# A change to a kernel

A Trainium2 kernel in Tile. Each change is traced through the code before it is run; then its result is given, and at the end why.

## The inputs

From the reference program:

~~~python
D_MODEL = 2048
BATCH = 1
SEQ = 512
DEPTH = 2
GRID_W = 64
CTX_LEN = 256
D_MLSTM = D_MODEL // 2
N_MLSTM_HEADS = 4
MLSTM_HEAD_DIM = D_MLSTM // N_MLSTM_HEADS
MLSTM_CHUNK = 64
QK_CONV = 3
N_DIR = 2
D_POOL = D_MODEL - D_MLSTM
POOL_WINDOWS = (2, 4, 8, 16)
N_POOL_GROUPS = len(POOL_WINDOWS)
POOL_GROUP_DIM = D_POOL // N_POOL_GROUPS
N_GATE = 2 * N_DIR * N_MLSTM_HEADS
N_IN_EVEN = 5 * D_MLSTM + N_GATE + 2 * D_POOL
EVEN_SPLITS = (D_MLSTM, 2 * D_MLSTM, 3 * D_MLSTM, 4 * D_MLSTM, 5 * D_MLSTM,
               5 * D_MLSTM + N_GATE, 5 * D_MLSTM + N_GATE + D_POOL)
D_SGU = D_MODEL
N_SGU_HEADS = 8
SGU_HEAD_DIM = D_SGU // N_SGU_HEADS
SGU_CHUNK = 128
N_IN_ODD = 3 * D_SGU
N_EVEN = (DEPTH + 1) // 2
N_ODD = DEPTH // 2
DEEPNORM_ALPHA = (2.0 * DEPTH) ** 0.25
DEEPNORM_BETA = (8.0 * DEPTH) ** -0.25
LN_EPS = 1e-5
kernel_name = "hybrid_mlstm_pool_sgu_deepnorm_prefix"
_drawn_inputs = setup_inputs
def setup_inputs(seed: int = 0) -> dict:
    key = jax.random.key(seed)
    ks = jax.random.split(key, 24)
    def nrm(k, shape, s):
        return jax.random.normal(k, shape, jnp.float32) * s
    d = D_MODEL
    fgate_base = jnp.linspace(3.0, 6.0, N_MLSTM_HEADS, dtype=jnp.float32)
    return {
        "x": nrm(ks[0], (BATCH, SEQ, d), 1.0),
        "c": nrm(ks[1], (BATCH, d), 1.0),
        "ctx": nrm(ks[2], (BATCH, CTX_LEN, d), 1.0),
        "c_ctx": nrm(ks[3], (d,), 1.0),
        "ada_w": nrm(ks[4], (DEPTH, d, 3 * d), 0.5 * d ** -0.5),
        "ada_b": nrm(ks[5], (DEPTH, 3 * d), 0.02),
        "post_ln_g": 1.0 + nrm(ks[6], (DEPTH, d), 0.05),
        "post_ln_b": nrm(ks[7], (DEPTH, d), 0.02),
        "w_in_even": nrm(ks[8], (N_EVEN, d, N_IN_EVEN), d ** -0.5),
        "conv_qk": nrm(ks[9], (N_EVEN, QK_CONV, 2 * D_MLSTM), QK_CONV ** -0.5),
        "b_igate": nrm(ks[10], (N_EVEN, N_DIR, N_MLSTM_HEADS), 0.1),
        "b_fgate": fgate_base + nrm(ks[11], (N_EVEN, N_DIR, N_MLSTM_HEADS), 0.1),
        "mh_norm_g": 1.0 + nrm(ks[12], (N_EVEN, D_MLSTM), 0.05),
        "pool_w": nrm(ks[13], (N_EVEN, N_POOL_GROUPS, POOL_GROUP_DIM, POOL_GROUP_DIM), POOL_GROUP_DIM ** -0.5),
        "pool_scale": 1.0 + nrm(ks[14], (N_EVEN, D_POOL), 0.1),
        "w_out_even": nrm(ks[15], (N_EVEN, D_MLSTM + D_POOL, d), DEEPNORM_BETA * (D_MLSTM + D_POOL) ** -0.5),
        "w_in_odd": nrm(ks[16], (N_ODD, d, N_IN_ODD), d ** -0.5),
        "sgu_ln_g": 1.0 + nrm(ks[17], (N_ODD, D_SGU), 0.05),
        "sgu_ln_b": nrm(ks[18], (N_ODD, D_SGU), 0.02),
        "w_sp": nrm(ks[19], (N_ODD, N_SGU_HEADS, SGU_CHUNK, SGU_CHUNK), SGU_CHUNK ** -0.5),
        "b_sp": 1.0 + nrm(ks[20], (N_ODD, N_SGU_HEADS, SGU_CHUNK), 0.1),
        "w_out_odd": nrm(ks[21], (N_ODD, D_SGU, d), DEEPNORM_BETA * D_SGU ** -0.5),
    }
def setup_inputs(seed=0):
    import zlib
    import numpy as np
    out = dict(_drawn_inputs(seed))
    spreads = {}
    factors = {'ctx': 8.0,
     'c_ctx': 5.511,
     'ada_b': 5.491,
     'conv_qk': 127.835,
     'b_igate': 200.0,
     'b_fgate': 3.694,
     'mh_norm_g': 8.0,
     'pool_scale': 8.0,
     'sgu_ln_g': 8.0,
     'sgu_ln_b': 47.264,
     'b_sp': 7.679}
    for name, (base, spread) in spreads.items():
        noise = np.random.default_rng([zlib.crc32(name.encode()), seed]).standard_normal(out[name].shape)
        drawn = base * np.exp(spread * noise) if base else spread * noise
        out[name] = __import__('jax').numpy.asarray(drawn.astype(out[name].dtype))
    for name, factor in factors.items():
        out[name] = (out[name] * factor).astype(out[name].dtype)
    return out
~~~

## The kernel

This version passes the check below. Parts that the changes do not touch are left out, as marked.

~~~python
from contextlib import ExitStack
import numpy as np
import concourse.bass as bass
import concourse.tile as tile
from concourse import mybir
from concourse._compat import with_exitstack
F32 = mybir.dt.float32
F32R = mybir.dt.float32r
AF = mybir.ActivationFunctionType
ALU = mybir.AluOpType
PSUM = bass.MemoryType.PSUM
P = 128
D = 2048
KB = D // P
NL = 512
NC = 256
NT = NL // P
NH = 4
ALPHA = 4.0 ** 0.25
EPS = 1e-5
NEG = -1e30
K_ID, K_MF, K_MB, K_SEL, K_RC, K_GI, K_GF, K_S8 = 0, 128, 256, 384, 386, 642, 678, 714
K_ALL = 722
C_AB, C_CW, C_MH, C_PS, C_LG, C_LB, C_C, C_CC, C_BI, C_BF = 0, 96, 144, 152, 160, 176, 192, 208, 224, 225
C_ALL = 226
class Flow:
    def __init__(self):
        self.now, self.tasks = 0.0, []
    def spawn(self, gen):
        t = [self.now, gen]
        self.tasks.append(t)
        self.step(t)
        return t
    def step(self, t):
        while t in self.tasks and t[0] <= self.now:
            self.next(t)
    def next(self, t):
        try:
            t[0] = max(self.now, t[0]) + next(t[1])
        except StopIteration:
            self.tasks.remove(t)
    def pe(self, us):
        self.now += us
        for t in list(self.tasks):
            self.step(t)
    def drain(self, t):
        while t in self.tasks:
            self.next(t)
@with_exitstack
def tile_backbone(ctx: ExitStack, tc: tile.TileContext, io: dict, out: bass.AP):
    nc = tc.nc
    ve, sc, gp, te, dma = nc.vector, nc.scalar, nc.gpsimd, nc.tensor, nc.sync
    fl = Flow()
    big = ctx.enter_context(tc.tile_pool(name="big", bufs=1))
    wp = ctx.enter_context(tc.tile_pool(name="wp", bufs=1))
    pp = ctx.enter_context(tc.tile_pool(name="pp", bufs=8, space=PSUM))
    dr = ctx.enter_context(tc.tile_pool(name="dr", bufs=1, space=bass.MemoryType.DRAM))
    cst = ctx.enter_context(tc.tile_pool(name="cst", bufs=1))
    n_ = [0]
    def nm(s):
        n_[0] += 1
        return f"{s}_{n_[0]}"
    def ps():
        return pp.tile([P, 512], F32, tag="ps", name=nm("ps"))
    def f32(t):
        return t.bitcast(F32)
    co = cst.tile([P, C_ALL], F32, tag="co", name="co")
    dma.dma_start(co, io["cols"])
    kc = cst.tile([P, K_ALL], F32, tag="kc", name="kc")
    dma.dma_start(kc, io["consts"])
    ident = kc[:, K_ID:K_ID + P]
    ones = cst.tile([P, P], F32, tag="ones", name="ones")
    ve.memset(ones, 1.0)
    mh_ = cst.tile([P, 4], F32, tag="mhalf", name="mhalf")
    gp.memset(mh_, -0.5)
    adc = cst.tile([P, 64], F32, tag="adc", name="adc")
    def split(src, hi, lo):
        sc.copy(hi, src)
        ve.tensor_tensor(lo, src, f32(hi), ALU.subtract)
    def tanh_gate(o, x, tmp):
        sc.activation(tmp, x, AF.Tanh, scale=0.5)
        ve.scalar_tensor_tensor(o, tmp, 1.0, x, ALU.add, ALU.mult)
    def a_raws(src, nb):
        return [src[nb, hf] for hf in range(2)]
    def b_raws(src, c, pairs=range(8)):
        return [src[k2 * 256:(k2 + 1) * 256, c * 512:(c + 1) * 512].rearrange("(k p) n -> p k n", p=P)
                for k2 in pairs]
    even = [b + 2 * h + fb for h in range(NH) for b in (8, 16) for fb in range(2)]
    for h in range(NH):
        if h:
            even += [8 + 2 * h, 9 + 2 * h, 16 + 2 * h, 17 + 2 * h, 2 * h, 2 * h + 1]
        for b in (40, 24, 32, 48):
            even += [b + 2 * h, b + 2 * h + 1]
    ypairs = [0, 1, 2, 4, 5, 6, 3, 7]
    yorder = [2 * k2 + j for k2 in ypairs for j in range(2)]
    stream = []
    for nb in even:
        stream += a_raws(io["wie"], nb)
    ALL, H0, H1 = range(NT), (0, 1), (2, 3)
    out0 = [(0, ALL), (1, ALL), (2, H0), (3, H0), (2, H1), (3, H1)]
    vseq = [(0, H0), (1, H0), (0, H1), (1, H1), (2, ALL), (3, ALL)]
    out1 = [(0, ALL), (1, ALL), (2, ALL), (3, H0), (3, H1)]
    for c, _ in out0:
        stream += b_raws(io["woe"], c, ypairs)
    for c, _ in vseq:
        stream += b_raws(io["wv"], c)
    for nb in range(KB):
        stream += a_raws(io["wuz"], nb) + a_raws(io["wuz"], KB + nb)
    for c, _ in out1:
        stream += b_raws(io["woo"], c)
    raws, parts, used = [], [], [0]
    AHEAD = 2
    def weights():
        p = used[0]
        used[0] += 1
        while len(parts) < min(p + AHEAD + 1, 2 * len(stream)):
            q = len(parts)
            while len(raws) < min(q // 2 + 3, len(stream)):
                r = wp.tile([P, 1024], F32, tag="wraw", name=nm("wr"), bufs=3)
                src = stream[len(raws)]
                dma.dma_start(r if len(src.shape) == 2 else r.rearrange("p (k n) -> p k n", k=2), src)
                raws.append(r)
            hi = wp.tile([P, 512], F32R, tag="whi", name=nm("wh"), bufs=4)
            lo = wp.tile([P, 512], F32R, tag="wlo", name=nm("wl"), bufs=4)
            split(raws[q // 2][:, (q % 2) * 512:(q % 2 + 1) * 512], hi, lo)
            parts.append((hi, lo))
        return parts[p]
    def form_a(targets):
        for q in range(4):
            wh, wl = weights()
            us = 0.0
            for k4 in range(4):
                kb = 4 * q + k4
                a, b = wh[:, k4 * P:(k4 + 1) * P], wl[:, k4 * P:(k4 + 1) * P]
                first, last = kb == 0, kb == KB - 1
                for pt, xs in targets:
                    n, xh_, xl_ = xs(kb)
                    te.matmul(pt[:, :n], a, xh_, start=first, stop=False)
                    te.matmul(pt[:, :n], a, xl_, start=False, stop=False)
                    us += 3 * n * 0.000422
                for pt, xs in targets:
                    n, xh_, xl_ = xs(kb)
                    te.matmul(pt[:, :n], b, xh_, start=False, stop=last)
            fl.pe(us)
    def form_b(tbs, stat, order, before=None):
        pts = {t: ps() for t in tbs}
        for n, kb in enumerate(order):
# ... lines 148 to 150 left out
            for t in tbs:
# ... lines 152 to 154 left out
                te.matmul(pts[t], b, wh, start=False, stop=n == KB - 1)
            fl.pe(3 * 0.216 * len(tbs))
        return pts
    xh = [None] * KB
    xl = [None] * KB
    cy = [None] * KB
    def lat(kb):
        return NL, xh[kb], xl[kb]
    def cxt(kb):
        return NC, cy[kb][:, 0, :], cy[kb][:, 1, :]
    yd = dr.tile([KB, P, NL], F32, tag="yd", name="yd")
    ed = dr.tile([36, 768], F32, tag="ed", name="ed")
    h0d = dr.tile([6, P, NL], F32, tag="h0d", name="h0d")
    kcd = dr.tile([NH, P, 2, 2, NC], F32, tag="kcd", name="kcd")
    vcd = dr.tile([NH, P, 2, 2, 256], F32, tag="vcd", name="vcd")
    x1d = dr.tile([NL, D], F32, tag="x1d", name="x1d")
    def rstd_of(pool, var, n):
        t = pool.tile([P, 4], F32, tag="vae", name=nm("vae"), bufs=2)
        ve.tensor_scalar(t[:, :n], var, EPS, None, ALU.add)
        r_ = pool.tile([P, 4], F32, tag="rst", name=nm("rst"), bufs=2)
        gp.tensor_tensor(r_[:, :n], t[:, :n], mh_[:, :n], ALU.pow)
        return r_
    scol = cst.tile([P, KB], F32, tag="scol", name="scol")
    def ada(cs):
        for c in cs:
            src, col0 = (io["ag0"], c * 512) if c < 4 else (io["ada1"], (c - 4) * 512)
            acc = wp.tile([P, 512], F32, tag="aacc", name=nm("aacc"))
            for k2 in range(8):
                t = wp.tile([P, 2, 512], F32, tag="araw", name=nm("araw"))
                dma.dma_start(t, src[k2 * 256:(k2 + 1) * 256, col0:col0 + 512].rearrange("(k p) n -> p k n", p=P))
                yield 3.4
                for j in range(2):
                    kb = 2 * k2 + j
                    if kb == 0:
                        ve.tensor_scalar(acc, t[:, j, :], scol[:, 0:1], None, ALU.mult)
                    else:
                        ve.scalar_tensor_tensor(acc, t[:, j, :], scol[:, kb:kb + 1], acc, ALU.mult, ALU.add)
            yield 7.0
            pt = ps()
            for j in range(4):
                te.matmul(pt[:, j:j + 1], acc[:, j * P:(j + 1) * P], ones[:, 0:1], start=True, stop=True)
            s = slice(4 * c, 4 * c + 4)
            ve.tensor_tensor(adc[:, s], pt[:, 0:4], co[:, C_AB + 32 + 4 * c:C_AB + 36 + 4 * c], ALU.add)
    with ExitStack() as ev:
        at = ev.enter_context(tc.tile_pool(name="at", bufs=1))
        cc = at.tile([P, KB, 32], F32, tag="yp", name="cc", bufs=2)
        ve.memset(cc, 0.0)
        th = at.tile([P, 32], F32, tag="sm", name=nm("sm"), bufs=2)
        sc.activation(th, co[:, C_C:C_C + 32], AF.Tanh, scale=0.5)
        s2 = at.tile([P, 32], F32, tag="sm", name=nm("sm"), bufs=2)
        ve.scalar_tensor_tensor(s2, th, 1.0, co[:, C_C:C_C + 32], ALU.add, ALU.mult)
        ve.tensor_scalar(cc[:, :, 0], s2[:, 0:16], 0.5, None, ALU.mult)
        ve.tensor_scalar(cc[:, :, 1], s2[:, 16:32], 0.5, None, ALU.mult)
        ve.tensor_copy(scol, cc[:, :, 0])
        mhh = cst.tile([P, 16], F32, tag="mhh", name="mhh")
        ve.tensor_scalar(mhh, co[:, C_MH:C_MH + 16], 0.5, None, ALU.mult)
        slots = ["b0", "b1", "hg", "og", "zs", "b2", "araw", "cv"]
        st_ = {}
        def loads(kt):
            aws = []
            for q4 in range(4):
                tag = slots[(4 * kt + q4) % 8]
                if tag == "cv":
                    for j in (0, 2):
                        aw = at.tile([P, 2, 256], F32, tag=tag, name=nm("aw"), bufs=2)
# ... lines 220 to 222 left out
                aw = (wp if tag == "araw" else at).tile([P, 4, 256], F32, tag=tag, name=nm("aw"))
                dma.dma_start(aw, io["a0"][kt, :, q4])
                aws += [aw[:, j, :] for j in range(4)]
            xr = at.tile([P, 768], F32, tag=f"r{kt % 2}", name=nm("xr"))
            dma.dma_start(xr, io["xc"][kt])
            wr = wp.tile([P, 768], F32, tag="wraw", name=nm("wr"), bufs=3)
            dma.dma_start(wr, io["wh0"][kt])
            st_[kt] = [aws, xr, wr]
        def ada0(kt):
            pa = ps()
            for q4 in range(4):
                for j in range(4):
                    te.matmul(pa[32 * j:32 * j + 32, :256], cc[:, q4 * 4 + j, :], st_[kt][0][4 * q4 + j],
                              start=q4 == 0, stop=q4 == 3)
            asb = at.tile([P, 256], F32, tag="asb", name=nm("asb"), bufs=2)
            sc.copy(asb, pa[:, :256])
            st_[kt] += [pa, asb]
        def wsplit0(kt):
            ws = []
            for b in range(2):
                wh = wp.tile([P, 384], F32R, tag="whi", name=nm("wh"), bufs=4)
                wl = wp.tile([P, 384], F32R, tag="wlo", name=nm("wl"), bufs=4)
                split(st_[kt][2][:, b * 384:(b + 1) * 384], wh, wl)
                ws.append((wh, wl))
            st_[kt].append(ws)
        def mod0(kt):
# ... lines 249 to 252 left out
            md = at.tile([P, 4], F32, tag="md", name=nm("md"), bufs=2)
            ve.tensor_scalar(md[:, 0:2], pb[:, 0:2], co[:, C_AB + kt:C_AB + kt + 1], None, ALU.add)
            ve.tensor_scalar(md[:, 2:4], pb[:, 2:4], co[:, C_AB + 16 + kt:C_AB + 17 + kt], 1.0, ALU.add, ALU.add)
            xm = at.tile([P, 768], F32, tag=f"r{2 + kt % 2}", name=nm("xm"))
            ve.tensor_scalar(xm[:, 0:NL], xr[:, 0:NL], md[:, 2:3], md[:, 0:1], ALU.mult, ALU.add)
            xh[kt] = big.tile([P, NL], F32R, tag=f"xh{kt}", name=nm("xh"))
            xl[kt] = big.tile([P, NL], F32R, tag=f"xl{kt}", name=nm("xl"))
            cy[kt] = big.tile([P, 2, NC], F32R, tag=f"cy{kt}", name=nm("cy"))
            split(xm[:, 0:NL], xh[kt], xl[kt])
            ve.tensor_scalar(xm[:, NL:768], xr[:, NL:768], md[:, 3:4], md[:, 1:2], ALU.mult, ALU.add)
            split(xm[:, NL:768], cy[kt][:, 0, :], cy[kt][:, 1, :])
        h0 = [ps() for _ in range(6)]
        def head0(kt, bs):
            for b in bs:
                wh, wl = st_[kt][5][b // 3]
                s = slice((b % 3) * P, (b % 3 + 1) * P)
                te.matmul(h0[b], wh[:, s], xh[kt], start=kt == 0, stop=False)
                te.matmul(h0[b], wh[:, s], xl[kt], start=False, stop=False)
                te.matmul(h0[b], wl[:, s], xh[kt], start=False, stop=kt == KB - 1)
# ... lines 272 to 286 left out
        def conv(pt, n, ch):
            w = C_CW + 3 * ch
            cv = at.tile([P, NL], F32, tag="cv", name=nm("cv"), bufs=2)
            sc.activation(cv[:, :n], pt[:, :n], AF.Copy, scale=co[:, w + 1:w + 2])
            ve.scalar_tensor_tensor(cv[:, 1:n], pt[:, 0:n - 1], co[:, w:w + 1], cv[:, 1:n], ALU.mult, ALU.add)
            ve.scalar_tensor_tensor(cv[:, 0:n - 1], pt[:, 1:n], co[:, w + 2:w + 3], cv[:, 0:n - 1], ALU.mult, ALU.add)
            tt = at.tile([P, NL], F32, tag="tt", name=nm("tt"), bufs=2)
            tanh_gate(cv[:, :n], cv[:, :n], tt[:, :n])
            return cv[:, :n]
        def v_copy(pt, n):
            vs = at.tile([P, NL], F32, tag="tt", name=nm("tt"), bufs=2)
            sc.copy(vs[:, :n], pt[:, :n])
            return vs[:, :n]
        def v_out(vs, n, to):
            yield 1.0
            pv = ps()
            for j in range(n // P):
                te.transpose(pv[:, j * P:(j + 1) * P], vs[:, j * P:(j + 1) * P], ident)
            for j in range(0, n // P, 2):
                split(pv[:, j * P:(j + 2) * P].rearrange("p (j f) -> p j f", f=P), *to(j // 2))
        qT, kT, vv = {}, {}, {}
        def qkv_tiles(h):
            n = iter(range(KB))
            def tile_(*shape):
                return big.tile([P, *shape], F32R, tag=f"cy{next(n)}", name=nm("qkv"))
            qT[h] = [[tile_(NL) for fb in range(2)] for j in range(2)]
            kT[h] = [[tile_(NL) for fb in range(2)] + [tile_(2, NC)] for j in range(2)]
            vv[h] = [[tile_(2, 256) for J2 in range(3)] for j in range(2)]
        def q_out(cv, h, fb):
            split(cv, qT[h][0][fb], qT[h][1][fb])
        def k_out(cv, h, fb):
            split(cv, kT[h][0][fb], kT[h][1][fb])
        def vl_out(vs, h, fb):
            s = slice(fb * P, (fb + 1) * P)
            return fl.spawn(v_out(vs, NL, lambda i: [vv[h][j][1 + i][:, :, s] for j in range(2)]))
        def ctx_in(h):
            for j in range(2):
                dma.dma_start(f32(kT[h][j][2]), kcd[h][:, j])
                dma.dma_start(f32(vv[h][j][0]), vcd[h][:, j])
        R = 36
        gr = at.tile([P, KB, 16], F32, tag="asb", name="gr", bufs=2)
        dma.dma_start(gr, io["wg"])
        gw = at.tile([P, KB, 32], F32R, tag="yp", name="gw", bufs=2)
        sc.copy(gw[:, :, 0:16], gr)
        ve.tensor_tensor(gw[:, :, 16:32], gr, f32(gw[:, :, 0:16]), ALU.subtract)
        pg, pgc = ps(), ps()
        for kb in range(KB):
# ... lines 334 to 336 left out
        for b in range(6):
            src = conv(h0[b], NL, b if b < 2 else 6 + b) if b < 4 else v_copy(h0[b], NL)
            dma.dma_start(h0d[b], src)
        bc = cst.tile([P, 22, 8], F32, tag="bc", name="bc")
        idx = {}
        i = 0
        for I in range(2, 6):
            for J in range(I, -1, -1):
                idx[I, J] = i
                i += 1
        for I in range(2, 6):
            idx["n", I] = i
            i += 1
        def gate_rows_task():
            def row(slot):
                return at.tile([R, 768], F32, tag=f"r{slot}" if slot < 5 else "aT", name=nm("ga"))
            gs = at.tile([32, 768], F32, tag="r0", name=nm("ga"))
            sc.copy(gs[:, 0:NC], pgc[0:32, :NC])
            sc.copy(gs[:, NC:768], pg[0:32, :])
            yield 1.5
            rows = {}
            for nme, kcol, bcol, slot in (("i", K_GI, C_BI, 1), ("f", K_GF, C_BF, 2)):
                p1, p2 = ps(), ps()
                te.matmul(p1[0:R, :NC], kc[0:32, kcol:kcol + R], gs[:, 0:NC], start=True, stop=True)
                te.matmul(p2[0:R, :], kc[0:32, kcol:kcol + R], gs[:, NC:768], start=True, stop=True)
                t = row(slot)
                for a0, a1, pt in ((0, NC, p1), (NC, 768, p2)):
                    ve.tensor_scalar(t[:, a0:a1], pt[0:R, 0:a1 - a0], co[0:R, bcol:bcol + 1], None, ALU.add)
                    ve.tensor_scalar(t[32:R, a0:a1][:, ::-1], pt[32:R, 0:a1 - a0], co[32:R, bcol:bcol + 1], None, ALU.add)
                rows[nme] = t
            gi, gz = rows["i"], rows["f"]
            yield 3.0
            ea = row(3)
            ve.scalar_tensor_tensor(ea, gz, -1.0, gz, ALU.mult, ALU.max)
            sc.activation(ea, ea, AF.Exp, scale=-1.0)
            yield 1.0
            yy = row(4)
            ve.tensor_scalar(yy, ea, 2.0, None, ALU.add)
            ve.reciprocal(yy, yy)
            ve.tensor_tensor(yy, yy, ea, ALU.mult)
            y2 = row(5)
            ve.tensor_tensor(y2, yy, yy, ALU.mult)
            yield 3.0
            pl = row(0)
            ve.tensor_scalar(pl, y2, 1.0 / 17, None, ALU.mult)
            for d in (15, 13, 11, 9, 7, 5, 3):
                ve.scalar_tensor_tensor(pl, pl, 1.0 / d, y2, ALU.add, ALU.mult)
                if d in (11, 5):
                    yield 2.6
            ve.scalar_tensor_tensor(pl, pl, 1.0, yy, ALU.add, ALU.mult)
            ve.tensor_scalar(gz, gz, 0.0, None, ALU.min)
            ve.scalar_tensor_tensor(gz, pl, -2.0, gz, ALU.mult, ALU.add)
            yield 2.6
            pf, ee, cm = row(3), row(4), row(5)
            for b in range(6):
                s = slice(b * P, (b + 1) * P)
                ve.tensor_tensor_scan(pf[:, s], ones[0:R, :], gz[:, s], 0.0, ALU.mult, ALU.add)
            yield 2.0
            ve.tensor_tensor(ee, gi, pf, ALU.subtract)
            for b in range(6):
                s = slice(b * P, (b + 1) * P)
                ve.tensor_tensor_scan(cm[:, s], ee[:, s], ee[:, s], NEG, ALU.max, ALU.max)
            yield 3.0
            en = row(1)
            ve.tensor_copy(en, ee)
            for a0, a1 in ((0, NC), (NC, 768)):
                ve.tensor_copy(en[32:R, a0:a1][:, ::-1], ee[32:R, a0:a1])
            dma.dma_start(ed, en)
            mc = at.tile([R, 8], F32, tag="mc", name="mc")
            ve.memset(mc, 0.0)
            for b in range(6):
                s, e1 = slice(b * P, (b + 1) * P), slice(b * P + P - 1, b * P + P)
                if b < 2:
                    ve.tensor_tensor(mc[:, b + 1:b + 2], mc[:, b:b + 1], cm[:, e1], ALU.max)
                else:
                    ve.tensor_scalar(cm[:, s], cm[:, s], mc[:, b:b + 1], None, ALU.max)
                    ve.tensor_copy(mc[:, b + 1:b + 2], cm[:, e1])
                ve.tensor_tensor(mc[:, b + 1:b + 2], mc[:, b + 1:b + 2], pf[:, e1], ALU.add)
            yield 3.0
            nmr = row(0)
            ve.tensor_tensor(nmr[:, NC:], pf[:, NC:], cm[:, NC:], ALU.add)
            ve.tensor_scalar(nmr[:, NC:], nmr[:, NC:], -1.0, 88.0, ALU.mult, ALU.min)
            sc.activation(nmr[:, NC:], nmr[:, NC:], AF.Exp)
            cij = at.tile([R, 18], F32, tag="cij", name="cij")
            ve.memset(cij, 0.0)
            for I in range(2, 6):
                for J in range(I - 1, -1, -1):
                    k, e1 = idx[I, J], slice(J * P + P - 1, J * P + P)
                    ve.tensor_tensor(cij[:, k:k + 1], cij[:, k - 1:k], pf[:, e1], ALU.add)
            yield 2.0
            pcol = ps()
            todo = [(idx[I, J], I, True) for I in range(2, 6) for J in range(I, -1, -1)]
            todo += [(idx["n", I], I, False) for I in range(2, 6)]
            for g0 in range(0, 22, 6):
                rt = at.tile([R, 6, P], F32, tag=f"r{1 + (g0 // 6) % 2}", name=nm("rt"))
                for n, (k, I, op) in enumerate(todo[g0:g0 + 6]):
                    src = (cm if op else nmr)[:, I * P:(I + 1) * P]
                    for p0, t in ((0, rt[0:32, n, :]), (32, rt[32:R, n, ::-1])):
                        p1 = p0 + (32 if p0 == 0 else 4)
                        if op:
                            ve.tensor_scalar(t, src[p0:p1], -1.0, cij[p0:p1, k:k + 1], ALU.mult, ALU.add)
                        else:
                            ve.tensor_copy(t, src[p0:p1])
                yield 2.0
                for n, (k, I, op) in enumerate(todo[g0:g0 + 6]):
                    te.matmul(pcol[:, k * 8:k * 8 + 8], rt[:, n, :], kc[0:R, K_S8:K_S8 + 8], start=True, stop=True)
            ve.tensor_copy(bc, pcol[:, :176].rearrange("p (a b) -> p a b", b=8))
        t_gates = fl.spawn(gate_rows_task())
        def attention(h):
            es = []
            for d in range(2):
                r = h + 32 * d
                e_ = at.tile([P, 768], F32, tag=f"r{d}", name=nm("es"))
                dma.dma_start(e_, ed[r:r + 1, :].to_broadcast([P, 768]))
                es.append(e_)
            hg = at.tile([P, 4, 256], F32, tag="hg", name=nm("hg"))
            hgs[h] = hg
            for I in range(4):
# ... lines 455 to 460 left out
                for d in range(2):
                    w = at.tile([P, 768], F32, tag=f"r{3 + d}", name=nm("w"))
                    Is = 2 + I if d == 0 else 5 - I
                    def col(Js):
                        return bc[:, idx[Is, Js], 4 * d + h:4 * d + h + 1]
                    for J in range(6):
                        s = slice(J * P, (J + 1) * P)
                        if J < 2:
                            Js = J if d == 0 else 1 - J
                        else:
                            Js = J if d == 0 else 7 - J
                            if Js > Is:
                                continue
                        src = es[d][:, s]
                        if Js == Is:
                            src = at.tile([P, P], F32, tag="em", name=nm("em"), bufs=2)
                            ve.tensor_tensor(src, es[d][:, s], kc[:, K_MF + d * P:K_MF + (d + 1) * P], ALU.add)
                        sc.activation(w[:, s], src, AF.Exp, bias=col(Js))
                    w_.append(w)
                sb = at.tile([P, 768], F32, tag="r2", name=nm("sb"))
                sc.activation(sb[:, NC:], s1, AF.Copy, scale=1.0 / 64)
                sc.activation(sb[:, 0:NC], s2_[:, 0:NC], AF.Copy, scale=1.0 / 64)
                yield 4.0
                wf, wb = w_
                nf, nb = NC + (I + 1) * P, NC + I * P
                dn = at.tile([P, 4], F32, tag="dn", name=nm("dn"), bufs=2)
                ve.scalar_tensor_tensor(wf[:, 0:nf], sb[:, 0:nf], 1.0, wf[:, 0:nf], ALU.mult, ALU.mult, accum_out=dn[:, 0:1])
                if I == 0:
                    ve.scalar_tensor_tensor(wb, sb, 1.0, wb, ALU.mult, ALU.mult, accum_out=dn[:, 1:2])
                else:
                    ve.scalar_tensor_tensor(wb[:, 0:NC], sb[:, 0:NC], 1.0, wb[:, 0:NC], ALU.mult, ALU.mult, accum_out=dn[:, 2:3])
                    ve.scalar_tensor_tensor(wb[:, nb:], sb[:, nb:], 1.0, wb[:, nb:], ALU.mult, ALU.mult, accum_out=dn[:, 3:4])
                    ve.tensor_tensor(dn[:, 1:2], dn[:, 2:3], dn[:, 3:4], ALU.add)
                rd = at.tile([P, 2], F32, tag="rd", name=nm("rd"), bufs=2)
                ve.scalar_tensor_tensor(rd, dn[:, 0:2], -1.0, dn[:, 0:2], ALU.mult, ALU.max)
                for d, Is in ((0, 2 + I), (1, 5 - I)):
                    ve.tensor_tensor(rd[:, d:d + 1], rd[:, d:d + 1], bc[:, idx["n", Is], 4 * d + h:4 * d + h + 1], ALU.max)
                ve.reciprocal(rd, rd)
                if I == 0:
                    sc.activation(wb, wb, AF.Copy, scale=rd[:, 1:2])
                else:
                    sc.activation(wb[:, 0:NC], wb[:, 0:NC], AF.Copy, scale=rd[:, 1:2])
                    sc.activation(wb[:, nb:], wb[:, nb:], AF.Copy, scale=rd[:, 1:2])
                    ve.tensor_scalar(wb[:, NC:nb], wf[:, NC:nb], rd[:, 0:1], None, ALU.mult)
                ve.scalar_tensor_tensor(wb[:, 0:NC], wf[:, 0:NC], rd[:, 0:1], wb[:, 0:NC], ALU.mult, ALU.add)
                ve.scalar_tensor_tensor(wb[:, nb:nf], wf[:, nb:nf], rd[:, 0:1], wb[:, nb:nf], ALU.mult, ALU.add)
                yield 5.0
                aT = at.tile([P, 2, 6, P], F32R, tag="aT", name=nm("aT"))
                t1, t2 = ps(), ps()
                for J in range(6):
                    te.transpose((t1 if J < 4 else t2)[:, (J % 4) * P:(J % 4 + 1) * P], wb[:, J * P:(J + 1) * P], ident)
                for J0, J1, t in ((0, 4, t1), (4, 6, t2)):
                    src = t[:, :(J1 - J0) * P].rearrange("p (j f) -> p j f", f=P)
                    sc.activation(aT[:, 0, J0:J1, :], src, AF.Copy, scale=0.5)
                    ve.scalar_tensor_tensor(aT[:, 1, J0:J1, :], src, 0.5, f32(aT[:, 0, J0:J1, :]), ALU.mult, ALU.subtract)
                yield 3.0
                po = ps()
                for n, (J, a, b) in enumerate((J, a, b) for J in range(6) for a, b in ((0, 0), (0, 1), (1, 0))):
# ... lines 519 to 521 left out
        def o_out(pt, h, fb):
            to = at.tile([P, NL], F32, tag="tt", name=nm("tt"), bufs=2)
            sc.activation(to, pt, AF.Tanh, scale=0.5)
            yield 1.0
            pv = ps()
            for j in range(4):
                te.transpose(pv[:, j * P:(j + 1) * P], to[:, j * P:(j + 1) * P], ident)
            ve.tensor_copy(ogt[h][:, :, fb * P:(fb + 1) * P], pv.rearrange("p (j f) -> p j f", f=P))
        def finish(h):
            hg = hgs[h]
            mv = at.tile([P, 4, 2], F32, tag="mv", name=nm("mv"), bufs=2)
            for I in range(4):
                ve.scalar_tensor_tensor(hg[:, I, :], ogt[h][:, I, :], 1.0, hg[:, I, :], ALU.add, ALU.mult)
                st = at.tile([P, 6], F32, tag="st", name=nm("st"), bufs=2)
                ve.bn_stats(st, hg[:, I, :])
                ve.bn_aggr(mv[:, I, :], st)
            yield 4.0
            rs = rstd_of(at, mv[:, :, 1], 4)
            yield 2.0
            for I in range(4):
                ve.tensor_scalar(hg[:, I, :], hg[:, I, :], mv[:, I, 0:1], rs[:, I:I + 1], ALU.subtract, ALU.mult)
            yield 1.5
            for fb in range(2):
                pt = ps()
# ... lines 546 to 548 left out
                yt = at.tile([P, NL], F32, tag="yt", name=nm("yt"), bufs=1)
                ve.scalar_tensor_tensor(yt, pt, mhh[:, yb:yb + 1], zst[h][:, fb, :], ALU.mult, ALU.mult)
                dma.dma_start(yd[yb], yt)
        yps = {}
        def u_out(pt):
            u = at.tile([P, 8, 64], F32, tag="cv", name=nm("pu"), bufs=2)
            sc.copy(u, pt.rearrange("p (r c) -> p r c", c=64))
            return u
        def pooling(g, us):
            pwt = at.tile([P, 2, 256], F32, tag="pwt", name=nm("pwt"))
            dma.dma_start(pwt, io["pw"][:, g])
            rr = []
            for fb in range(2):
                u = us[fb]
                cur = at.tile([P, 8, 80], F32, tag="r0", name=nm("pa"))
                gp.memset(cur, 0.0)
                gp.tensor_copy(cur[:, :, 8:72], u)
                w, a, b = 1, 8, 72
                while w < (2 << g):
                    sl, sr = (1, 0) if w == 1 else (w // 2, w // 2)
                    nx = at.tile([P, 8, 80], F32, tag="r1" if w in (1, 4) else "r2", name=nm("pa"))
                    a, b = (8, 72) if 2 * w == (2 << g) else (max(a - sr, sl), min(b + sl, 80 - sr))
                    if 2 * w < (2 << g):
                        gp.memset(nx, 0.0)
                    gp.tensor_tensor(nx[:, :, a:b], cur[:, :, a - sl:b - sl], cur[:, :, a + sr:b + sr], ALU.add)
                    cur, w = nx, 2 * w
                yield 4.0 * (g + 1)
                r_ = at.tile([P, 8, 64], F32, tag=f"r{3 + fb}", name=nm("pr"))
                rc = kc[:, None, K_RC + 64 * g:K_RC + 64 * (g + 1)].to_broadcast([P, 8, 64])
                ve.tensor_tensor(r_, cur[:, :, 8:72], rc, ALU.mult)
                ve.tensor_tensor(r_, r_, u, ALU.subtract)
                rr.append(r_)
            yield 2.0
            yps[g] = []
            for fb in range(2):
                pt = ps()
                for k2 in range(2):
                    te.matmul(pt, pwt[:, k2, fb * P:(fb + 1) * P], rr[k2].rearrange("p r c -> p (r c)"),
                              start=k2 == 0, stop=k2 == 1)
                yt = at.tile([P, NL], F32, tag="yp", name=nm("yp"), bufs=2)
# ... lines 589 to 591 left out
        def zp_out(pt, g, fb):
            to = at.tile([P, NL], F32, tag="tt", name=nm("tt"), bufs=2)
            zp = at.tile([P, NL], F32, tag="cv", name=nm("cv"), bufs=2)
            tanh_gate(zp, pt, to)
            yp = yps[g][fb]
            ve.tensor_tensor(yp, yp, zp, ALU.mult)
            dma.dma_start(yd[8 + 2 * g + fb], yp)
        for h in range(NH):
            ko = at.tile([P, 2, 2, NC], F32R, tag="hg", name=nm("ko"))
            for fb in range(2):
                pc = ps()
                form_a([(pc, cxt)])
                split(conv(pc, NC, 8 + 2 * h + fb), ko[:, 0, fb, :], ko[:, 1, fb, :])
            dma.dma_start(kcd[h], f32(ko))
            vo = at.tile([P, 2, 2, 256], F32R, tag="og", name=nm("vo"))
# ... lines 607 to 618 left out
        for h in range(NH):
# ... lines 620 to 622 left out
            for b in (2, 3, 4, 5, 0, 1):
                fb, out_ = b % 2, (q_out, k_out, vl_out)[b // 2]
                if h == 0:
                    src = at.tile([P, NL], F32, tag="tt" if b > 3 else "cv", name=nm("h0"), bufs=2)
                    dma.dma_start(src, h0d[b])
                else:
                    pt = ps()
                    form_a([(pt, lat)])
                    src = v_copy(pt, NL) if b > 3 else conv(pt, NL, (b // 2) * 8 + 2 * h + fb)
                t_v.append(out_(src, h, fb))
            for t in t_v:
                if t is not None:
# ... lines 635 to 643 left out
            ogt[h] = at.tile([P, 4, 256], F32, tag="og", name=nm("og"))
# ... lines 645 to 649 left out
            zst[h] = at.tile([P, 2, NL], F32, tag="zs", name=nm("zs"))
            for fb in range(2):
                pt = ps()
                form_a([(pt, lat)])
                to = at.tile([P, NL], F32, tag="tt", name=nm("tt"), bufs=2)
# ... lines 655 to 668 left out
    la = ctx.enter_context(tc.tile_pool(name="la", bufs=1))
    def row_bc(src, tag):
        t = la.tile([P, D], F32, tag=tag, name=nm(tag))
        dma.dma_start(t, src.to_broadcast([P, D]))
        return t
    def gate_rows(c0):
        g = la.tile([P, D], F32, tag="row0", name=nm("grow"))
        for c in range(4):
            pt = ps()
            for j in range(4):
                k = c0 + 4 * c + j
                te.matmul(pt[:, j * P:(j + 1) * P], adc[:, k:k + 1].to_broadcast([P, P]), ident, start=True, stop=True)
            sc.copy(g[:, c * 512:(c + 1) * 512], pt)
        return g
    yh, yl = [None] * KB, [None] * KB
    def y_stat(kb, t):
        return yh[kb][:, t * P:(t + 1) * P], yl[kb][:, t * P:(t + 1) * P]
    def out_phase(seq, resid, gate, order, before, norm, finish):
        z = [la.tile([P, D], F32, tag=f"z{t}", name=nm("z")) for t in range(NT)]
        st = [la.tile([P, 4, 6], F32, tag=f"st{t}", name=nm("st")) for t in range(NT)]
        g = []
        def product(c, tbs, before=None):
            s = slice(c * 512, (c + 1) * 512)
            xr = {}
            for t in tbs:
                xr[t] = la.tile([P, 512], F32, tag="t2", name=nm("xres"), bufs=4)
                dma.dma_start(xr[t], resid[t * P:(t + 1) * P, s])
            pts = form_b(tbs, y_stat, order, before)
            if not g:
                g.append(gate())
            for t in tbs:
                ve.tensor_tensor(z[t][:, s], pts[t], g[0][:, s], ALU.mult)
                ve.scalar_tensor_tensor(z[t][:, s], xr[t], ALPHA, z[t][:, s], ALU.mult, ALU.add)
                ve.bn_stats(st[t][:, c, :], z[t][:, s])
        last = None
        for n, (c, tbs) in enumerate(seq):
            product(c, tbs, before if n == 0 else None)
            if c == 3:
                if last is not None:
                    fl.drain(last)
                for t in tbs:
                    m2 = la.tile([P, 2], F32, tag="m2", name=nm("m2"), bufs=2)
                    ve.bn_aggr(m2, st[t])
                    norm(t, z[t], m2, rstd_of(la, m2[:, 1:2], 1))
                last = fl.spawn(finish(tbs[0] // 2, z))
        return last
    def y0_ready(n):
        for i in range(0 if n == 0 else n + 2, min(n + 3, KB)):
            kb = yorder[i]
            yt = wp.tile([P, NL], F32, tag="yld", name=nm("yld"), bufs=2)
            dma.dma_start(yt, yd[kb])
            yh[kb] = big.tile([P, NL], F32R, tag=f"xh{kb}", name=nm("yh"))
            yl[kb] = big.tile([P, NL], F32R, tag=f"xl{kb}", name=nm("yl"))
            split(yt, yh[kb], yl[kb])
    G = cst.tile([P, KB], F32, tag="G", name="G")
    B = cst.tile([P, KB], F32, tag="B", name="B")
    rows0 = []
    def gate0():
        fl.drain(t_ada)
        ss = adc[:, 16:48]
        ve.scalar_tensor_tensor(G, ss[:, 16:32], 1.0, co[:, C_LG:C_LG + 16], ALU.add, ALU.mult)
        ve.scalar_tensor_tensor(B, ss[:, 16:32], 1.0, co[:, C_LB:C_LB + 16], ALU.add, ALU.mult)
        ve.tensor_tensor(B, B, ss[:, 0:16], ALU.add)
        rows0.append(row_bc(io["lng0"], "row1"))
        rows0.append(row_bc(io["lnb0"], "row2"))
        return gate_rows(0)
    m = [[None] * KB, [None] * KB]
    def norm0(t, z, m2, r_):
        ve.tensor_scalar(z, z, m2[:, 0:1], r_[:, 0:1], ALU.subtract, ALU.mult)
    def finish0(hf, z):
        tag = "cy" if hf == 0 else "xh"
        yield 4.0
        for k2 in range(8):
            pt = ps()
            for j in range(2):
                for t in range(2):
                    kb = 2 * k2 + j
                    te.transpose(pt[:, (2 * j + t) * P:(2 * j + t + 1) * P], z[2 * hf + t][:, kb * P:(kb + 1) * P], ident)
            for j in range(2):
                kb = 2 * k2 + j
                m[hf][kb] = big.tile([P, 2, NC], F32R, tag=f"{tag}{kb}", name=nm("xn"))
                xt = la.tile([P, NC], F32, tag="xt", name=nm("xt"), bufs=2)
                ve.tensor_scalar(xt, pt[:, j * NC:(j + 1) * NC], G[:, kb:kb + 1], B[:, kb:kb + 1], ALU.mult, ALU.add)
                split(xt, m[hf][kb][:, 0, :], m[hf][kb][:, 1, :])
            yield 1.0
        for t in (2 * hf, 2 * hf + 1):
            gp.tensor_tensor(z[t], z[t], rows0[0], ALU.mult)
            gp.tensor_tensor(z[t], z[t], rows0[1], ALU.add)
            dma.dma_start(x1d[t * P:(t + 1) * P, :], z[t])
    t_n = out_phase(out0, io["x"], gate0, yorder, y0_ready, norm0, finish0)
    def m_stat(kb, t):
        s = slice((t % 2) * P, (t % 2 + 1) * P)
        return m[t // 2][kb][:, 0, s], m[t // 2][kb][:, 1, s]
    def lat1(hf):
        return lambda kb: (NC, m[hf][kb][:, 0, :], m[hf][kb][:, 1, :])
    y1 = [None] * KB
    v = [None] * NT
    vst = [la.tile([P, 4, 6], F32, tag=f"st{t}", name=nm("vst")) for t in range(NT)]
    def v_evac(pts, c):
        for t, pt in pts.items():
            s = slice(c * 512, (c + 1) * 512)
            if v[t] is None:
                v[t] = la.tile([P, D], F32, tag=f"z{t}", name=nm("v"))
            sc.copy(v[t][:, s], pt)
            ve.bn_stats(vst[t][:, c, :], v[t][:, s])
    nat = list(range(KB))
    def v_products(seq):
        for c, tbs in seq:
            if tbs[0] == 2:
                fl.drain(t_n)
            v_evac(form_b(tbs, m_stat, nat), c)
# ... lines 780 to 782 left out
    wb_ = la.tile([P, 16, P], F32, tag="row2", name="wb")
# ... lines 784 to 787 left out
    def v_norm():
        for t in range(NT):
            m2 = la.tile([P, 2], F32, tag="m2", name=nm("m2"), bufs=2)
            ve.bn_aggr(m2, vst[t])
            r_ = rstd_of(la, m2[:, 1:2], 1)
            nb_ = la.tile([P, 1], F32, tag="nb", name=nm("nb"), bufs=2)
            ve.scalar_tensor_tensor(nb_, m2[:, 0:1], -1.0, r_[:, 0:1], ALU.mult, ALU.mult)
            sc.activation(v[t], v[t], AF.Identity, bias=nb_[:, 0:1], scale=r_[:, 0:1])
            yield 3.0
            ve.tensor_tensor(v[t], v[t], sg, ALU.mult)
            ve.tensor_tensor(v[t], v[t], sbb, ALU.add)
            yield 2.0
    t_vn = fl.spawn(v_norm())
    t_ada2 = None
    def sgu(nb, pu, pz):
# ... lines 803 to 806 left out
        s1 = la.tile([P, 4, P], F32, tag="t2", name=nm("s1"), bufs=4)
        ve.tensor_tensor(s1, pq.rearrange("p (t s) -> p t s", s=P), bsp[:, hh:hh + 1, :].to_broadcast([P, 4, P]), ALU.add)
        s1f = s1.rearrange("p t s -> p (t s)")
        zt = la.tile([P, NL], F32, tag="t2", name=nm("zt"), bufs=4)
# ... lines 811 to 814 left out
        y1[nb] = big.tile([P, NL], F32, tag=f"xl{nb}", name=nm("y1"))
# ... lines 816 to 825 left out
    def gate1():
        fl.drain(t_ada2)
        rows1.append(row_bc(io["lng1"], "row1"))
        rows1.append(row_bc(io["lnb1"], "row2"))
        return gate_rows(48)
    def y1_ready(n):
        for kb in range(0 if n == 0 else n + 2, min(n + 3, KB)):
            yh[kb] = big.tile([P, NL], F32R, tag=f"cy{kb}", name=nm("yh"))
            yl[kb] = big.tile([P, NL], F32R, tag=f"xh{kb}", name=nm("yl"))
            split(y1[kb], yh[kb], yl[kb])
    def norm1(t, z, m2, r_):
        nb_ = la.tile([P, 1], F32, tag="nb", name=nm("nb"), bufs=2)
        ve.scalar_tensor_tensor(nb_, m2[:, 0:1], -1.0, r_[:, 0:1], ALU.mult, ALU.mult)
        for c in range(4):
            s = slice(c * 512, (c + 1) * 512)
            sc.activation(z[:, s], z[:, s], AF.Identity, bias=nb_[:, 0:1], scale=r_[:, 0:1])
            ve.tensor_tensor(z[:, s], z[:, s], rows1[0][:, s], ALU.mult)
            (gp if c == 0 else ve).tensor_tensor(z[:, s], z[:, s], rows1[1][:, s], ALU.add)
            dma.dma_start(out[t * P:(t + 1) * P, s], z[:, s])
    def finish1(hf, z):
        yield 0.0
    fl.drain(out_phase(out1, x1d, gate1, nat, y1_ready, norm1, finish1))
def _constants():
# ... lines 849 to 856 left out
    for g in range(4):
        w = 2 << g
        lo, hi = np.maximum(p - w // 2, 0), np.minimum(p + w - 1 - w // 2, 63)
        k[:, K_RC + 64 * g:K_RC + 64 * (g + 1)] = 1.0 / (hi - lo + 1)
    for d in range(2):
        for h in range(4):
# ... lines 863 to 867 left out
def _layout(i):
# ... lines 869 to 887 left out
    def blocks(w):
        n = w.shape[1] // P
        return c_(w.reshape(2, 8, P, n, P).transpose(3, 0, 2, 1, 4).reshape(n, 2, P, 1024))
    even = np.concatenate([wie[:, :5120], wie[:, 5136:]], axis=1)
    odd = f("w_in_odd")[0]
    a0 = aw[0][:, :4096].reshape(4, 4, P, 2, KB, P).transpose(4, 2, 0, 1, 3, 5).reshape(KB, P, 4, 4, 256)
    wh0 = np.concatenate([wie[:, s:s + 256] for s in (0, 1024, 2048)], axis=1).reshape(KB, P, 768)
    return {
# ... lines 896 to 901 left out
        "wg": c_(wie[:, 5120:5136].reshape(KB, P, 16).transpose(1, 0, 2)),
        "wie": blocks(even),
        "pw": c_(f("pool_w")[0].reshape(4, 2, P, 256).transpose(2, 0, 1, 3)),
        "ag0": c_(aw[0][:, 4096:]),
# ... lines 906 to 919 left out
def kernel(**inputs):
# ... lines 921 to 925 left out
    for name, a in _layout(inputs).items():
        arrays[f"in_{name}_dram"] = a
        io[name] = nc.dram_tensor(f"in_{name}_dram", a.shape, F32, kind="ExternalInput").ap()
    out = nc.dram_tensor("out_0_dram", (NL, D), F32, kind="ExternalOutput").ap()
# ... lines 930 to 934 left out
~~~

## The check

Each version is built for the chip and then run in the instruction-level simulator with its race detector on. The run must end, and the outputs must be finite and agree with the reference within bounds. A version can fail by a data race, a semaphore race, a deadlock, NaN or inf, wrong values, a read of memory that it has not written, or a refusal by the build. The simulator fills memory that was never written with NaN and refuses most reads of bytes that still belong to an earlier tile. Tile gives a tile its slot at its first write; tiles of one tag take their slots in the order in which the code first writes them, while other ready work may be reordered; a deadlock over slots is found when the kernel is built. The race detector takes semaphore waits and drains, with what follows from them, as order. Queue order serves between TensorE's matmuls and transposes, except in the row-tile case below; on another engine it does not order a compute instruction's write after an earlier compute instruction's read, whatever the distance. It also counts as data races, when nothing orders them, two engines on one PSUM bank and 32-partition quadrant, reads included; two matmuls from different row tiles of one tiling mode into one bank and quadrant; and two Pool instructions in which different Q7 cores both read or both write the same 16 partitions, the cores being counted from each operand's start partition. A wait on an engine's compute instruction covers its earlier compute instructions. Most reads of SBUF or PSUM bytes last written under another tensor's name are refused, padding included.

## Change 1, to the kernel above

~~~diff
--- before.py
+++ after.py
@@ -36,7 +36,7 @@
             self.next(t)
     def next(self, t):
         try:
-            t[0] = max(self.now, t[0]) + next(t[1])
+            t[0] = max(self.now - 2.6, t[0]) + next(t[1])
         except StopIteration:
             self.tasks.remove(t)
     def pe(self, us):
@@ -74,9 +74,9 @@
     mh_ = cst.tile([P, 4], F32, tag="mhalf", name="mhalf")
     gp.memset(mh_, -0.5)
     adc = cst.tile([P, 64], F32, tag="adc", name="adc")
-    def split(src, hi, lo):
+    def split(src, hi, lo, eng=None):
         sc.copy(hi, src)
-        ve.tensor_tensor(lo, src, f32(hi), ALU.subtract)
+        (eng or ve).scalar_tensor_tensor(lo, src, 1.0, f32(hi), ALU.mult, ALU.subtract)
     def tanh_gate(o, x, tmp):
         sc.activation(tmp, x, AF.Tanh, scale=0.5)
         ve.scalar_tensor_tensor(o, tmp, 1.0, x, ALU.add, ALU.mult)
@@ -109,6 +109,8 @@
     for c, _ in out1:
         stream += b_raws(io["woo"], c)
     raws, parts, used = [], [], [0]
+    e0 = 2 * 2 * len(even)
+    on_pool = set(range(64)) | set(range(e0 + 32, e0 + 160))
     AHEAD = 2
     def weights():
         p = used[0]
@@ -122,7 +124,7 @@
                 raws.append(r)
             hi = wp.tile([P, 512], F32R, tag="whi", name=nm("wh"), bufs=4)
             lo = wp.tile([P, 512], F32R, tag="wlo", name=nm("wl"), bufs=4)
-            split(raws[q // 2][:, (q % 2) * 512:(q % 2 + 1) * 512], hi, lo)
+            split(raws[q // 2][:, (q % 2) * 512:(q % 2 + 1) * 512], hi, lo, gp if q in on_pool and q % 2 else None)
             parts.append((hi, lo))
         return parts[p]
     def form_a(targets):
@@ -186,9 +188,9 @@
                 for j in range(2):
                     kb = 2 * k2 + j
                     if kb == 0:
-                        ve.tensor_scalar(acc, t[:, j, :], scol[:, 0:1], None, ALU.mult)
+                        gp.tensor_scalar(acc, t[:, j, :], scol[:, 0:1], None, ALU.mult)
                     else:
-                        ve.scalar_tensor_tensor(acc, t[:, j, :], scol[:, kb:kb + 1], acc, ALU.mult, ALU.add)
+                        gp.scalar_tensor_tensor(acc, t[:, j, :], scol[:, kb:kb + 1], acc, ALU.mult, ALU.add)
             yield 7.0
             pt = ps()
             for j in range(4):
@@ -353,7 +355,7 @@
             gs = at.tile([32, 768], F32, tag="r0", name=nm("ga"))
             sc.copy(gs[:, 0:NC], pgc[0:32, :NC])
             sc.copy(gs[:, NC:768], pg[0:32, :])
-            yield 1.5
+            yield 2.7
             rows = {}
             for nme, kcol, bcol, slot in (("i", K_GI, C_BI, 1), ("f", K_GF, C_BF, 2)):
                 p1, p2 = ps(), ps()
@@ -365,38 +367,38 @@
                     ve.tensor_scalar(t[32:R, a0:a1][:, ::-1], pt[32:R, 0:a1 - a0], co[32:R, bcol:bcol + 1], None, ALU.add)
                 rows[nme] = t
             gi, gz = rows["i"], rows["f"]
-            yield 3.0
+            yield 5.4
             ea = row(3)
             ve.scalar_tensor_tensor(ea, gz, -1.0, gz, ALU.mult, ALU.max)
             sc.activation(ea, ea, AF.Exp, scale=-1.0)
-            yield 1.0
+            yield 1.8
             yy = row(4)
             ve.tensor_scalar(yy, ea, 2.0, None, ALU.add)
             ve.reciprocal(yy, yy)
             ve.tensor_tensor(yy, yy, ea, ALU.mult)
             y2 = row(5)
             ve.tensor_tensor(y2, yy, yy, ALU.mult)
-            yield 3.0
+            yield 5.4
             pl = row(0)
             ve.tensor_scalar(pl, y2, 1.0 / 17, None, ALU.mult)
             for d in (15, 13, 11, 9, 7, 5, 3):
                 ve.scalar_tensor_tensor(pl, pl, 1.0 / d, y2, ALU.add, ALU.mult)
                 if d in (11, 5):
-                    yield 2.6
+                    yield 4.7
             ve.scalar_tensor_tensor(pl, pl, 1.0, yy, ALU.add, ALU.mult)
             ve.tensor_scalar(gz, gz, 0.0, None, ALU.min)
             ve.scalar_tensor_tensor(gz, pl, -2.0, gz, ALU.mult, ALU.add)
-            yield 2.6
+            yield 4.7
             pf, ee, cm = row(3), row(4), row(5)
             for b in range(6):
                 s = slice(b * P, (b + 1) * P)
                 ve.tensor_tensor_scan(pf[:, s], ones[0:R, :], gz[:, s], 0.0, ALU.mult, ALU.add)
-            yield 2.0
+            yield 3.6
             ve.tensor_tensor(ee, gi, pf, ALU.subtract)
             for b in range(6):
                 s = slice(b * P, (b + 1) * P)
                 ve.tensor_tensor_scan(cm[:, s], ee[:, s], ee[:, s], NEG, ALU.max, ALU.max)
-            yield 3.0
+            yield 5.4
             en = row(1)
             ve.tensor_copy(en, ee)
             for a0, a1 in ((0, NC), (NC, 768)):
@@ -412,7 +414,7 @@
                     ve.tensor_scalar(cm[:, s], cm[:, s], mc[:, b:b + 1], None, ALU.max)
                     ve.tensor_copy(mc[:, b + 1:b + 2], cm[:, e1])
                 ve.tensor_tensor(mc[:, b + 1:b + 2], mc[:, b + 1:b + 2], pf[:, e1], ALU.add)
-            yield 3.0
+            yield 5.4
             nmr = row(0)
             ve.tensor_tensor(nmr[:, NC:], pf[:, NC:], cm[:, NC:], ALU.add)
             ve.tensor_scalar(nmr[:, NC:], nmr[:, NC:], -1.0, 88.0, ALU.mult, ALU.min)
@@ -423,7 +425,7 @@
                 for J in range(I - 1, -1, -1):
                     k, e1 = idx[I, J], slice(J * P + P - 1, J * P + P)
                     ve.tensor_tensor(cij[:, k:k + 1], cij[:, k - 1:k], pf[:, e1], ALU.add)
-            yield 2.0
+            yield 3.6
             pcol = ps()
             todo = [(idx[I, J], I, True) for I in range(2, 6) for J in range(I, -1, -1)]
             todo += [(idx["n", I], I, False) for I in range(2, 6)]
@@ -437,7 +439,7 @@
                             ve.tensor_scalar(t, src[p0:p1], -1.0, cij[p0:p1, k:k + 1], ALU.mult, ALU.add)
                         else:
                             ve.tensor_copy(t, src[p0:p1])
-                yield 2.0
+                yield 3.6
                 for n, (k, I, op) in enumerate(todo[g0:g0 + 6]):
                     te.matmul(pcol[:, k * 8:k * 8 + 8], rt[:, n, :], kc[0:R, K_S8:K_S8 + 8], start=True, stop=True)
             ve.tensor_copy(bc, pcol[:, :176].rearrange("p (a b) -> p a b", b=8))
@@ -562,7 +564,7 @@
                 u = us[fb]
                 cur = at.tile([P, 8, 80], F32, tag="r0", name=nm("pa"))
                 gp.memset(cur, 0.0)
-                gp.tensor_copy(cur[:, :, 8:72], u)
+                gp.tensor_scalar(cur[:, :, 8:72], u, 1.0, None, ALU.mult)
                 w, a, b = 1, 8, 72
                 while w < (2 << g):
                     sl, sr = (1, 0) if w == 1 else (w // 2, w // 2)
@@ -570,7 +572,7 @@
                     a, b = (8, 72) if 2 * w == (2 << g) else (max(a - sr, sl), min(b + sl, 80 - sr))
                     if 2 * w < (2 << g):
                         gp.memset(nx, 0.0)
-                    gp.tensor_tensor(nx[:, :, a:b], cur[:, :, a - sl:b - sl], cur[:, :, a + sr:b + sr], ALU.add)
+                    gp.scalar_tensor_tensor(nx[:, :, a:b], cur[:, :, a - sl:b - sl], 1.0, cur[:, :, a + sr:b + sr], ALU.mult, ALU.add)
                     cur, w = nx, 2 * w
                 yield 4.0 * (g + 1)
                 r_ = at.tile([P, 8, 64], F32, tag=f"r{3 + fb}", name=nm("pr"))
@@ -752,8 +754,8 @@
                 split(xt, m[hf][kb][:, 0, :], m[hf][kb][:, 1, :])
             yield 1.0
         for t in (2 * hf, 2 * hf + 1):
-            gp.tensor_tensor(z[t], z[t], rows0[0], ALU.mult)
-            gp.tensor_tensor(z[t], z[t], rows0[1], ALU.add)
+            gp.scalar_tensor_tensor(z[t], z[t], 1.0, rows0[0], ALU.mult, ALU.mult)
+            gp.scalar_tensor_tensor(z[t], z[t], 1.0, rows0[1], ALU.mult, ALU.add)
             dma.dma_start(x1d[t * P:(t + 1) * P, :], z[t])
     t_n = out_phase(out0, io["x"], gate0, yorder, y0_ready, norm0, finish0)
     def m_stat(kb, t):
~~~

### Trace

1. The hunks, in order.
- `Flow.next`: `self.now` becomes `self.now - 2.6`. Host-side emission order only.
- `split`: gains `eng`; the subtraction becomes `scalar_tensor_tensor(lo, src, 1.0, f32(hi), mult, subtract)`. Touches every `hi`/`lo` pair, with sources in SBUF or PSUM.
- `e0`, `on_pool`: a set of part indices.
- `weights`: odd `q` in `on_pool` passes `gp`. Tags `wraw`, `whi`, `wlo`.
- `ada`: the `acc` chain moves from VectorE to Pool. Tags `aacc`, `araw`; reads `scol`.
- `gate_rows_task`: yields lengthened; nothing else.
- `pooling`: a copy becomes multiply by 1.0; the add becomes `(x * 1.0) + y`. Tags `r0`, `r1`, `r2`.
- `finish0`: the two in-place Pool ops on `z[t]` take the three-operand form.

2. `next`. A task starts with `t[0] = self.now`, so the first yield gives now + yield, as before. Later, take now = 20.0, t[0] = 18.0 and a yield of 1.0. The old rule gives 21.0. The new one gives max(17.4, 18.0) + 1.0 = 19.0, at or below now, so `step` resumes the task again in the same call. With t[0] = 10.0 it gives 18.4. Can `step` loop for ever? Each pass adds a positive yield, at least 1.0 in the printed tasks that are spawned into the loop, and `finish1` yields 0.0 once and then ends. The lag is at most 2.6, so few extra resumptions happen. `drain` loops on `next` until the generator ends and does not look at time. Every loop terminates.

3. Does the earlier emission let two live tiles of a tag cross into a slot cycle? `finish0` is the densest case: `yield 4.0`, then eight yields of 1.0. `form_b` calls `fl.pe` with 2.59 for four blocks and 1.30 for two. One call may now emit two `k2` trips together. Each trip takes `ps()`, writes four transposes, reads them in two `tensor_scalar`s, and only then yields. So no PSUM tile of this task is open across a yield, and a burst adds no open bank. The open `pts` are two to four of eight banks. `xt` has two slots, each consumed by its `split` in the same trip.

4. Do the `finish0` tiles collide with the products? For hf = 0 the tags are `cy{kb}`, the old qkv tiles, while the remaining H1 products read `xh`/`xl`. For hf = 1 the tag is `xh`, but that task is spawned after `product(3, H1)` has emitted its last matmul. `z{t}` is taken over by `v[t]` only in `v_evac`: half 0 was finished by `fl.drain(last)` at the second c = 3, and half 1 by `if tbs[0] == 2: fl.drain(t_n)`. Those drains hold whatever the clock rule is.

5. The gate task. Its yields now total 2.7+5.4+1.8+5.4+4.7+4.7+4.7+3.6+5.4+5.4+3.6 plus four of 3.6, about 62 µs. The context products printed give four `form_a([(pc, cxt)])`-sized calls per head if the two V blocks match the two K blocks; each is 16·3·256·0.000422 = 5.2 µs, about 83 µs over four heads. So the task has room to finish before head 0. Does it share tags meanwhile? It uses `r0`..`r4`, `aT`, `mc`, `cij`; the printed context loop uses `hg`, `og`, `cv`, `tt`. `pcol` stays open over its 3.6 yields, one bank, as before. The lines that wait on `t_gates` and spawn attention and pooling are left out; the diff does not touch them, and their behaviour is not assumed further. Hardware ordering of `bc` and `ed` is tracked by tile, since `bc` is a tile and `ed` is a DRAM tile.

6. `split` on VectorE. (src · 1.0) − hi equals src − hi exactly in fp32. With a PSUM source, as in `v_out`, only `src` is in PSUM and `f32(hi)` is in SBUF, so the limit of one PSUM tensor input is kept. The 3-D shape [128, 2, 128] matches on all operands. The same instruction with a PSUM source and an F32R output already stands in attention's `aT[:, 1, J0:J1, :]` line, so the operand form is established there.

7. `on_pool`. `even` holds 16 + 8 + 3·14 = 66 entries, 132 raws, 264 parts; `e0 = 2 * 2 * len(even)` = 264. That agrees. The second range is q = 296..423: out0 takes 6·8·2 = 96 parts (264..359) and vseq the next 96 (360..455), so it lies in the wide streams. q = 1: `hi` by ScalarE, `lo` by Pool, both from `raws[0][:, 512:1024]`. q = 63 is the last of the first range and q = 297 the first odd one of the second; q = 424 returns to VectorE. All three operands are SBUF tiles, so the rule that Pool cannot reach PSUM is met.

8. Could the Pool queue block on a `wlo` slot? At `weights()` number p the parts reach p + 2. Part q = p + 2 needs the slot of part p − 2, whose matmuls were emitted before the call. The matmuls of part p wait on its `lo`, which waits only on `hi`, its raw tile and that older slot. Pool work queued ahead, `rstd_of`'s pow, pooling, `ada` or `z[t]`, depends on earlier-emitted producers. The Trainium skill's SBUF page says a VectorE op with two SBUF inputs and a Pool op reading SBUF contend for a lock; that costs time and each instruction still ends. No cycle appears.

9. `ada` on Pool. kb = 0 writes all 512 columns of `acc` by `gp.tensor_scalar` before any read; kb = 1..15 update it in place with scalar `scol[:, kb:kb + 1]`, written by `ve.tensor_copy(scol, cc[:, :, 0])`. Operands are SBUF. `t` is `[P, 2, 512]` from DMA. The PE's read of `acc`, and the next c's overwrite, are tile dependencies across engines. `pt` is evacuated by VectorE still, so no PSUM reaches Pool.

10. Pool against Pool. The skill warns that consecutive Pool instructions are no barrier between cores when one reads partitions a different core wrote. Here `acc`, `cur`/`nx`, `z[t]` and the `lo` tiles all start at partition 0 and span 128, so core k reads and writes its own 16. Cross-core overlap does not arise.

11. `pooling`. For g = 0: `cur` memset, columns 8:72 filled by u·1.0; w = 1, sl, sr = 1, 0, so a, b = 8, 72 and the sum reads 7:71 and 8:72. For g = 3 the trips run w = 1, 2, 4, 8 with the old indices and memsets of `nx`; the last reads 0:64 and 16:80 with a, b = 8, 72. All inside 80 and all zero-filled or written. Only the opcode changes. `u` is an SBUF tile filled by `sc.copy`.

12. `finish0`. (z·1)·rows0[0], then (z·1)+rows0[1], same order and values; the DMA to `x1d` follows as a dependent read of `z[t]`.

13. Is the three-operand form accepted on Pool? The Trainium skill does not say this for `scalar_tensor_tensor`; nothing in it forbids the opcode there, and Pool is described as running elementwise kernels from software. This stays the one open risk, a build refusal, together with the unseen spawning lines under the altered clock. The riskiest new access is the Pool write of F32R `lo` read by matmuls; its slot order is closed by `AHEAD = 2` against four `wlo` slots. Tile shapes and values are unchanged, and no fault was established. The forecast is a pass.

Verdict before the run: it passes the check (chance of passing: 80 in 100).

### Result

The version was refused by the build.

~~~text
ValueError: I-1401: Engine Pool is invalid for TensorScalarPtr instruction. Must be DVE. A scalar_tensor_tensor runs only on the Vector engine (DVE), and the compiler refuses the program. Use nc.vector.scalar_tensor_tensor
  line 605, in tile_backbone: form_a([(pc, cxt)])
  line 132, in form_a: wh, wl = weights()
  line 127, in weights: split(raws[q // 2][:, (q % 2) * 512:(q % 2 + 1) * 512], hi, lo, gp if q in on_pool and q % 2 else None)
  line 79, in split: (eng or ve).scalar_tensor_tensor(lo, src, 1.0, f32(hi), ALU.mult, ALU.subtract)
~~~

## Trying a fix

The build refuses Pool as the engine of a `scalar_tensor_tensor`, which runs only on VectorE. The first `weights()` call, from `form_a([(pc, cxt)])`, makes parts 0 to 2; q = 1 is odd and in `on_pool`, so `split` receives `gp` and issues its new subtraction there. The changed line in `split` set this off. The same opcode goes to `gp` in `ada`'s kb > 0 branch, in the sum of `pooling` and twice in `finish0`. This repair keeps this work on Pool in accepted forms. Multiplying by 1.0 adds nothing, so four of the lines become `tensor_tensor`, an opcode that the kernel already ran on Pool. `ada` needs its product: a `tensor_scalar` scales `t[:, j, :]` in place, then a `tensor_tensor` adds it to `acc`.

~~~diff
--- before.py
+++ after.py
@@ -77,5 +77,5 @@
     def split(src, hi, lo, eng=None):
         sc.copy(hi, src)
-        (eng or ve).scalar_tensor_tensor(lo, src, 1.0, f32(hi), ALU.mult, ALU.subtract)
+        (eng or ve).tensor_tensor(lo, src, f32(hi), ALU.subtract)
     def tanh_gate(o, x, tmp):
         sc.activation(tmp, x, AF.Tanh, scale=0.5)
@@ -191,5 +191,6 @@
                         gp.tensor_scalar(acc, t[:, j, :], scol[:, 0:1], None, ALU.mult)
                     else:
-                        gp.scalar_tensor_tensor(acc, t[:, j, :], scol[:, kb:kb + 1], acc, ALU.mult, ALU.add)
+                        gp.tensor_scalar(t[:, j, :], t[:, j, :], scol[:, kb:kb + 1], None, ALU.mult)
+                        gp.tensor_tensor(acc, t[:, j, :], acc, ALU.add)
             yield 7.0
             pt = ps()
@@ -573,5 +574,5 @@
                     if 2 * w < (2 << g):
                         gp.memset(nx, 0.0)
-                    gp.scalar_tensor_tensor(nx[:, :, a:b], cur[:, :, a - sl:b - sl], 1.0, cur[:, :, a + sr:b + sr], ALU.mult, ALU.add)
+                    gp.tensor_tensor(nx[:, :, a:b], cur[:, :, a - sl:b - sl], cur[:, :, a + sr:b + sr], ALU.add)
                     cur, w = nx, 2 * w
                 yield 4.0 * (g + 1)
@@ -755,6 +756,6 @@
             yield 1.0
         for t in (2 * hf, 2 * hf + 1):
-            gp.scalar_tensor_tensor(z[t], z[t], 1.0, rows0[0], ALU.mult, ALU.mult)
-            gp.scalar_tensor_tensor(z[t], z[t], 1.0, rows0[1], ALU.mult, ALU.add)
+            gp.tensor_tensor(z[t], z[t], rows0[0], ALU.mult)
+            gp.tensor_tensor(z[t], z[t], rows0[1], ALU.add)
             dma.dma_start(x1d[t * P:(t + 1) * P, :], z[t])
     t_n = out_phase(out0, io["x"], gate0, yorder, y0_ready, norm0, finish0)
~~~

No printed `scalar_tensor_tensor` is left on Pool. `t` is not read again after its in-place scaling, and the next DMA into `araw` waits for the add; no tile or slot is added. The remaining risks are that Pool also refuses `tensor_scalar`, with the pointer scalar in `ada` or the immediate in `pooling`, and a slot cycle under the altered emission clock in left-out lines. Both seem less likely than a pass. Chance of passing: 83 in 100.

The patched version passed the check.

The run confirms that the placement of `scalar_tensor_tensor` was the fault and that Pool also takes `tensor_scalar` with a pointer scalar. The patched version was not run on a chip. It cures the fault, keeps the work on Pool and gives up only the three-operand form, on VectorE's splits too. No hunk was tested alone. "`t` is not read again" is false: the `tensor_tensor` into `acc` reads it.

## Why change 1 failed

The deciding rule comes from the message: a `scalar_tensor_tensor` builds only for VectorE, whatever its operands are. Before the change every printed `scalar_tensor_tensor` was on `ve`, and the elementwise work that the printed lines gave to `gp` used `memset`, `tensor_copy` and `tensor_tensor`, which protected these lines.

On a chip. The build refuses this version, so no program exists and nothing reaches a chip.

The trace in hindsight. Step 13 went wrong. It asked "Is the three-operand form accepted on Pool?" and closed on "nothing in it forbids the opcode there", which takes the absence of a prohibition for permission. It named a build refusal as the open risk and still forecast a pass.

Steps 7, 9, 11 and 12 checked Pool operands, bounds and values, but not whether Pool may issue the instruction. Step 11's "Only the opcode changes" passed over the very thing in question.

The printed code gave a strong hint, not proof: `finish0` already used `gp.tensor_tensor` for exactly this work, and no printed line put the three-operand form on `gp`.

Step 11 also misread the last trip for g = 3. At w = 8 both `sl` and `sr` are `w // 2` = 4, so with a, b = 8, 72 the sum reads 4:68 and 12:76, not 0:64 and 16:80. These are still inside 80, so the step's conclusion stands. Step 1 overstates the reach of `split`: the `hi`/`lo` halves of `gw` and `aT` are written without it.

The counts of steps 5 and 7 hold: 66 entries, 264 parts, second range 296..423, gate yields of 61.8 µs. The clock change and the longer gate yields, which steps 2 to 5 traced as far as the printed lines allow, remain in the patched version, as does the placement of the odd parts' subtraction and of the `acc` chain on Pool.

To carry over. When a change moves work from `ve` to `gp` or swaps one elementwise call for another on `gp`, check the instruction kind against the engine as well as the operands: `scalar_tensor_tensor` builds only on VectorE, while `tensor_tensor` and `tensor_scalar`, with an immediate or a pointer scalar, built on Pool here.
